# A change to a kernel

A Trainium2 kernel in raw Bass. Each change is traced through the code before it is run; then its result is given, and at the end why.

## The inputs

From the reference program:

~~~python
D_MODEL = 1024
BATCH = 1
SEQ = 512
DEPTH = 2
HEAD_DIM = 64
MEM_LEN = 256
NORM_EPS = 1e-6
Q_BLOCK = 128
NEG_INF = -1e30
FORCE_SCORE = 1e9
NSA_HEADS = 8
NSA_KV_HEADS = 2
NSA_GROUP = NSA_HEADS // NSA_KV_HEADS
NSA_CMP_LEN = 32
NSA_CMP_STRIDE = 16
NSA_SEL_LEN = 64
NSA_TOP_N = 8
NSA_WINDOW = 512
NSA_Q_BLOCK = 64
SWA_HEADS = 8
SWA_KV_HEADS = 2
SWA_GROUP = SWA_HEADS // SWA_KV_HEADS
SWA_WINDOW = 128
MLA_HEADS = 8
MLA_Q_RANK = 256
MLA_KV_RANK = 128
MLA_NOPE_DIM = 64
MLA_ROPE_DIM = 32
MLA_V_DIM = 64
ROPE_THETA = 10000.0
FOX_HEADS = 8
XA_HEADS = 4
N_BRANCH = 4
BRANCH_WIDTH = 512
D_FF = ((8 * D_MODEL + 3 * 256 - 1) // (3 * 256)) * 256
NSA_Q_COLS = NSA_HEADS * HEAD_DIM
NSA_KV_COLS = NSA_KV_HEADS * HEAD_DIM
SWA_Q_COLS = SWA_HEADS * HEAD_DIM
SWA_KV_COLS = SWA_KV_HEADS * HEAD_DIM
FOX_COLS = FOX_HEADS * HEAD_DIM
IN_COLS = sum(IN_SPLITS)
kernel_name = "hybrid_nsa_swa_mla_fox_gated_trunk"
~~~

The reference program's inputs, by name, type and shape:

~~~text
x: float32 [1, 512, 1024]
mem: float32 [1, 256, 1024]
positions: int32 [1, 512]
mix_norm_pre: float32 [2, 1024]
w_in: float32 [2, 1024, 4032]
nsa_cmp_w: float32 [2, 2, 32, 64, 64]
nsa_cmp_pe: float32 [2, 2, 32, 64]
swa_sinks: float32 [2, 8]
mla_q_norm: float32 [2, 256]
mla_w_q_up: float32 [2, 256, 768]
mla_kv_norm: float32 [2, 128]
mla_w_kv_up: float32 [2, 128, 1024]
fox_f_bias: float32 [2, 8]
w_branch: float32 [2, 4, 512, 1024]
w_gate: float32 [2, 4, 1024, 1024]
w_out: float32 [2, 1024, 1024]
mix_norm_post: float32 [2, 1024]
xa_norm_pre: float32 [2, 1024]
xa_mem_norm: float32 [2, 1024]
xa_w_q: float32 [2, 1024, 256]
xa_w_kv: float32 [2, 1024, 512]
xa_w_o: float32 [2, 256, 1024]
xa_norm_post: float32 [2, 1024]
ffn_norm_pre: float32 [2, 1024]
ffn_w_in: float32 [2, 1024, 5632]
ffn_w_out: float32 [2, 2816, 1024]
ffn_norm_post: float32 [2, 1024]
~~~

## The kernel

This version passes the check below. Parts that the changes do not touch are left out, as marked.

~~~python
import math
from contextlib import ExitStack
import concourse.bass as bass
import numpy as np
from concourse import mybir
from concourse.alu_op_type import AluOpType as ALU
F32 = mybir.dt.float32
F32R = mybir.dt.float32r
I32 = mybir.dt.int32
ACT = mybir.ActivationFunctionType
P = 128
S = 512
NT = S // P
D = 1024
KT = D // P
L = 2
M = 256
MT = M // P
EPS = 1e-6
HD = 64
H = 8
# ... lines 22 to 27 left out
ROT = 32
QR, KVR = 256, 128
BW = 512
NB = 4
FF = ((8 * D + 3 * 256 - 1) // (3 * 256)) * 256
FK = FF // P
# ... lines 34 to 43 left out
def offsets(parts):
    at, out = 0, {}
    for name, n in parts:
        out[name] = at
        at += n
# ... lines 49 to 59 stand in the diff
TURNS = [("v_cmp", 1), ("cmp", 32), ("v_sel", 1), ("sel", 32), ("v_win", 1), ("win", 32),
         ("v_swa", 1), ("swa", 32), ("v_mla", 4), ("mla", 32), ("v_fox", 4), ("fox", 32), ("v_xa", 2), ("xa", 16)]
# ... lines 62 to 68 left out
NORMS = [("mix_pre", KT), ("mlaq", 2), ("mlakv", 1), ("mix_post", KT), ("xa_pre", KT), ("xa_post", KT),
         ("ffn_pre", KT), ("ffn_post", KT)]
SQB, NSQ = offsets(NORMS)
# ... lines 72 to 81 stand in the diff
         ("ffn_post", KT), ("mlaq", QR // P), ("mlakv", KVR // P)]
GB, NG = offsets(GAINS)
# ... lines 84 to 86 left out
RESIDS = [("mix_post", KT), ("xa_post", KT), ("ffn_post", KT)]
RB, NRS = offsets(RESIDS)
# ... lines 89 to 93 left out
PJ_KV, PJ_N = 8, 16
TWO_PI = 2 * math.pi
MAGIC = 1.5 * 2.0 ** 23
def two_pi_parts():
    parts, rest = [], TWO_PI
    for _ in range(3):
        unit = 2.0 ** (math.floor(math.log2(rest)) - 6)
# ... lines 101 to 106 left out
        self.gate, self.filler, self.heads = gate, filler, heads
# ... lines 108 to 148 left out
FOX = Pass("fox", filler=whole("gate3"))
XA = Pass("xa", heads=XH)
def build(nc, x, mem, positions, mix_norm_pre, w_in, nsa_cmp_w, nsa_cmp_pe, swa_sinks, mla_q_norm, mla_w_q_up,
# ... lines 152 to 154 left out
    with ctx:
        def sb(name, shape, dt=F32, stack=ctx):
            return stack.enter_context(nc.sbuf_tensor(name, shape, dt))
        def sem(name):
            return ctx.enter_context(nc.semaphore(name))
        trunk = sb("trunk", [P, KT, S])
# ... lines 161 to 163 left out
        h_hi = sb("h_hi", [P, KT, S], F32R)
        h_lo = sb("h_lo", [P, KT, S], F32R)
        wide = sb("wide", [P, KT, S])
        ring = sb("ring", [P, RING, S])
        work, squares = ring[:, 0:2, :], ring[:, 2:4, :]
# ... lines 169 to 176 left out
        narrow = sb("narrow", [P, S])
        gains = sb("gains", [P, L * NG])
# ... lines 179 to 182 left out
        evac_scale = sb("evac_scale", [P, 2, 12])
# ... lines 184 to 204 left out
        mem_hat = nc.dram_tensor("mem_hat", (P, KT, M), F32, kind="Internal").ap()
        acc = [ctx.enter_context(nc.psum_tensor(f"acc{k}", [P, S], F32)) for k in range(2)]
# ... lines 207 to 219 left out
        with ExitStack() as st:
            p_hi = sb("p_hi", [P, 2, S], F32R, st)
            p_lo = sb("p_lo", [P, 2, S], F32R, st)
# ... lines 223 to 232 left out
            with ExitStack() as mix:
                proj = sb("proj", [P, PJ_N, S], F32, mix)
            with ExitStack() as cross:
                proj_x = sb("proj_x", [P, 6, S], F32, cross)
                m_hi = sb("m_hi", [P, KT, M], F32R, cross)
                m_lo = sb("m_lo", [P, KT, M], F32R, cross)
        with ExitStack() as st:
            a_hi = sb("a_hi", [P, FK, S], F32R, st)
            a_lo = sb("a_lo", [P, FK, S], F32R, st)
        wide_flat = wide[:, :, :].rearrange("p a b -> p (a b)")
        x_tok = wide_flat.rearrange("p (t d) -> p t d", t=NT)
# ... lines 244 to 254 stand in the diff
        turned_raw = [sem(f"turned_raw{k}") for k in range(2)]
        w_high = sem("w_high")
        w_ready = sem("w_ready")
        w_used = sem("w_used")
        part_ready = sem("part_ready")
        acc_free = [sem(f"acc_free{k}") for k in range(2)]
        q_high = sem("q_high")
# ... lines 262 to 276 left out
        head_done = sem("head_done")
        squared = sem("squared")
# ... lines 279 to 281 left out
        rstd_ready = sem("rstd_ready")
# ... lines 283 to 286 left out
        rbc_ready = sem("rbc_ready")
        split_in = sem("split_in")
        split_high = sem("split_high")
        split_ready = sem("split_ready")
        scaled_out = sem("scaled_out")
        trunk_new = sem("trunk_new")
        merged = sem("merged")
# ... lines 294 to 304 left out
        x_saved = sem("x_saved")
# ... lines 306 to 311 stand in the diff
        s_in = sem("s_in")
# ... lines 313 to 315 left out
        s_act = sem("s_act")
# ... lines 317 to 342 left out
        def unit_at(l, u, j):
# ... lines 344 to 349 stand in the diff
            eng.wait_ge(signal, due)
        def wait_chunk_read(eng, l, name, c):
            c += CB[name]
            wait_apart(eng, acc_free[c % 2], free_at(l, c, 1, 0) + 1)
        def wait_chunk(eng, l, name, k, j, n):
            q = SHAPE[name.rstrip("0123")][0]
            if n == q - 1:
                eng.wait_ge(w_used, unit_at(l, UB[name] + k, j) + 3)
            else:
                eng.wait_ge(part_ready, l * NPT + (2 * (q - 1)) * j + (PTB[name] + k * (q - 1) + n + 1))
        def units(eng, name, body, first=0, count=None):
            n = (dict(UNITS)[name] if count is None else count)
            if n // 2 > 1:
                with eng.Fori(0, n // 2) as j:
                    body(first, j)
                    body(first + 1, j)
            elif n // 2 == 1:
                body(first, 0)
                body(first + 1, 0)
            if n % 2:
                body(first + n - 1, 0)
        SHAPE = {"misc": (1, KT, P), "nsa": (1, KT, P), "swa": (1, KT, P), "mla": (1, KT, P), "fox": (1, KT, P),
# ... lines 372 to 377 left out
        def _(sp):
# ... lines 379 to 398 left out
            with sp.Fori(0, L) as l:
# ... lines 400 to 408 left out
                def w_cols(view, name, c0):
                    def body(k, j):
                        load(l, name, k, j, view[:, :, bass.ds(c0 + k * P + j * (2 * P), P)], KT, P)
                    units(sp, name, body)
# ... lines 413 to 425 left out
                for k in range(2):
                    u = UB["qup"] + k
                    sp.wait_ge(w_ready, unit_at(l, u, 0) + 1)
                    heads = slot(u, QR // P, 4 * P).rearrange("p k (h c) -> p k h c", h=4)
                    cols = q_up_v[l, :, :, k * 4 * (HD + ROT):(k + 1) * 4 * (HD + ROT)].rearrange(
                        "p k (h c) -> p k h c", h=4)
                    with nc.allow_non_contiguous_dma(reason="rotary halves, exchanged"):
# ... lines 433 to 437 left out
                        sp.dma_start(heads[:, 1, :, 0:HD + ROT], cols[:, 1, :, :]).then_inc(w_raw[u % 2], 16)
# ... lines 439 to 441 left out
                w_cols(w_in_v[l], "fox", C_FQ)
# ... lines 443 to 450 stand in the diff
                with sp.Fori(0, KT // 2) as c:
                    for half in range(2):
# ... lines 453 to 462 left out
        def _(pool):
# ... lines 464 to 528 left out
            def power(l, name):
                many = dict(NORMS)[name]
                for c in range(many - 1 if many == KT else 0):
                    sq = l * NSQ + (SQB[name] + c)
                    pool.wait_ge(squared, sq + 1)
                    if c == 0:
                        nc.gpsimd.tensor_tensor(square_sum[:, :], squares[:, 0, :], zero[:, 0:1].to_broadcast([P, S]),
                                                ALU.add).then_inc(summed, 1)
                    else:
                        pool.wait_ge(summed, sq + 2)
                        nc.gpsimd.tensor_tensor(square_sum[:, :], square_sum[:, :], squares[:, c % 2, :],
                                                ALU.add).then_inc(summed, 1)
                n = l * NNORM + NB_OF[name]
# ... lines 542 to 549 stand in the diff
                        a, b = kv * HD, (kv + 1) * HD
                        c, d = (1 - kv) * HD, (2 - kv) * HD
                        pool.memset(block_w[cv][a:b, :, c:d], 0.0).then_inc(blocks_zero, 1)
# ... lines 553 to 568 stand in the diff
            def split_high_part(l, u, j):
                act.wait_ge(w_raw[u % 2], raw_at(l, u, j))
                act.wait_ge(w_used, unit_at(l, u, j) + 1)
                nc.scalar.activation(w_hi[:, u % 2, :], w_f32[:, u % 2, :], ACT.Copy).then_inc(w_high, 1)
            def next_unit(l, name, k, j):
                split_high_part(l, UB[name] + k + 1, j)
            def evac(l, name, k, j, n, out_ap, in_ap=None, func=ACT.Copy, scale=1.0):
                q = SHAPE[name.rstrip("0123")][0]
                c = CB[name] + k * q + n
                wait_chunk(act, l, name, k, j, n)
                src = acc[c % 2][0:out_ap.shape[0], 0:out_ap.shape[-1]]
                nc.scalar.activation(out_ap, src, func, scale=scale).then_inc(acc_free[c % 2], 1)
            def project(l, name, to, scale=1.0, table=None):
                q = SHAPE[name][0]
                def body(k, j):
                    next_unit(l, name, k, j)
                    for n in range(q):
                        by = scale if table is None else evac_scale[:, table, bass.ds(2 * j + k, 1)]
                        evac(l, name, k, j, n, to(k * q + n, 2 * q * j), scale=by)
                units(act, name, body)
            def square_chunk(l, name, c, src, scale=1.0):
                sq = l * NSQ + SQB[name] + c
                act.wait_ge(summed, sq + (2 if c == 0 else 1))
                if c == 0:
                    act.wait_ge(rbc_ready, l * NNORM + (NB_OF[name] + 1))
                nc.scalar.activation(squares[:, c % 2, :], src, ACT.Square, scale=scale).then_inc(squared, 1)
# ... lines 595 to 604 stand in the diff
                nc.scalar.activation(dst, src, ACT.Copy).then_inc(turn_high, 1)
            def value_turns(l, name, count, rows, tiles):
# ... lines 607 to 707 left out
            nc.scalar.activation(cos_sin[r, :], ang[r, 1, :], ACT.Sin).then_inc(s_table, 1)
# ... lines 709 to 722 stand in the diff
                                     ACT.Tanh, scale=0.5).then_inc(ng_tanh, 1)
# ... lines 724 to 737 left out
                for k in range(2):
# ... lines 739 to 741 left out
                    for n in range(4):
                        c = 4 * k + n
                        act.wait_ge(rope, l * 12 + (6 + c))
                        nc.scalar.activation(proj[0:HD, c, :], acc[(CB["qup"] + c) % 2][0:HD, :], ACT.Copy,
                                             scale=-(HD + ROT) ** -0.5).then_inc(acc_free[(CB["qup"] + c) % 2], 1)
# ... lines 747 to 759 left out
                act.wait_ge(w_used, unit_at(l, UB["wout"], 0) + 2)
                for c in range(KT):
                    act.wait_ge(merged, l * NMG + (NMG - KT + c + 1))
# ... lines 763 to 802 stand in the diff
                    act.wait_ge(w_used, unit_at(l, UB["ffout"] + 3 * c + 2, 0) + 3)
                    square_chunk(l, "ffn_post", c, acc[ch % 2][:, :])
                    nc.scalar.activation(wide[:, c, :], acc[ch % 2][:, :], ACT.Copy).then_inc(acc_free[ch % 2], 1)
# ... lines 806 to 810 left out
        def _(pe):
# ... lines 812 to 826 left out
            def unit_terms(l, name, k, j, n0, n1, rhs, free=S):
                q, kts, width = SHAPE[name.rstrip("0123")]
                u = UB[name] + k
                per = 3 * kts
                for n in range(n0, n1):
                    m, r = divmod(n, per)
                    c = CB[name] + k * q + m
                    if n == 0:
                        pe.wait_ge(w_ready, unit_at(l, u, j) + 3)
                    if r == 0:
                        pe.wait_ge(acc_free[c % 2], free_at(l, c, q, j))
                    cols = P if name == "misc" else q * width
                    product(acc[c % 2][0:width, 0:free], weights(u, kts, cols, r // 3, m * width, width), rhs(r // 3),
                            r, per, w_used if m == q - 1 else part_ready)
            def whole_unit(l, name, k, j, rhs, free=S):
                q, kts, _ = SHAPE[name.rstrip("0123")]
                unit_terms(l, name, k, j, 0, 3 * q * kts, rhs, free)
            def h_rhs(kt):
# ... lines 845 to 847 left out
            def token_columns(bank, src, sem_):
                for i in range(NT):
# ... lines 850 to 856 stand in the diff
                    pe.wait_ge(summed, at + 1)
                    token_columns(PART_SUMS, square_sum, part_sums)
# ... lines 859 to 872 stand in the diff
                    wait_apart(pe, turn_ready, l * NTN + n + (t + 1))
# ... lines 874 to 945 left out
            def when_split(l, name, rhs):
                waited = set()
                def of_chunk(kt):
                    if kt not in waited:
                        pe.wait_ge(split_ready, l * NSP + (SPB[name] + kt + 1))
# ... lines 951 to 968 stand in the diff
            pe.wait_ge(s_rows, 16 * (2 * len(GAINS) + KVH + 4))
            nc.tensor.transpose(turn[0][:, 0:L * NG], gain_rows[:, :], ident[0:L * NG, 0:L * NG])
            nc.tensor.transpose(turn[0][:, P:P + L * 2 * CMP_LEN], pe_rows[:, :], ident[:, :]).then_inc(s_pe, 1)
# ... lines 972 to 991 left out
                ins.then_inc(s_mem_turned, 1)
# ... lines 993 to 1001 stand in the diff
                    ins = nc.tensor.transpose(SUMS[:, t * 3 * H:(t + 1) * 3 * H], narrow[g, t * P:(t + 1) * P],
                                              ident[g, g])
                ins.then_inc(ng_turned, 1)
                for cv in range(2):
# ... lines 1006 to 1010 left out
                    pe.wait_ge(acc_free[c % 2], free_at(l, c, 1, 0))
                    for n in range(CMP_LEN):
                        ins = nc.tensor.matmul(acc[c % 2][:, 0:NCP], block_w[cv][:, n, :], block_in[cv][:, n, :],
                                               start=(n == 0), stop=(n == CMP_LEN - 1))
# ... lines 1015 to 1020 stand in the diff
                        nc.tensor.transpose(bank[0:NCP, 0:P], vc_feat, ident[:, :]).then_inc(turned, 1)
                def chunk_values(name, chunk, tiles=NT, buf=proj):
# ... lines 1023 to 1053 left out
                for c in range(KT):
                    if c == 0:
# ... lines 1056 to 1074 stand in the diff
                    pe.wait_ge(acc_free[ch % 2], free_at(l, ch, 1, 0))
                    for k, kts in enumerate(FF_UNITS):
                        u = UB["ffout"] + 3 * c + k
                        pe.wait_ge(w_ready, unit_at(l, u, 0) + 3)
                        for kt in range(kts):
                            if c == 0:
                                pe.wait_ge(split_ready, l * NSP + (SPB["ffa"] + kt0 + kt + 1))
                            for m in range(3):
                                ins = product(acc[ch % 2][:, :], weights(u, kts, P, kt, 0, P),
                                              (a_hi[:, kt0 + kt, :], a_lo[:, kt0 + kt, :]), n, 3 * FK)
                                n += 1
# ... lines 1086 to 1092 stand in the diff
                    pe.wait_ge(s_act, KT + n - 1)
                for c in range(NT):
                    ins = nc.tensor.transpose(turn[n % 2][:, c * P:(c + 1) * P],
                                              trunk[:, half * NT + c, t * P:(t + 1) * P], ident[:, :])
                ins.then_inc(s_pe, 1)
# ... lines 1098 to 1104 stand in the diff
            dve.sem_inc(biased, CREDIT)
            dve.sem_inc(turn_ready, CREDIT)
            dve.sem_inc(head_done, CREDIT)
            def split_rest(l, u, j):
                dve.wait_ge(w_high, unit_at(l, u, j) + 1)
                nc.vector.tensor_tensor(w_lo[:, u % 2, :], w_f32[:, u % 2, :], w_hi[:, u % 2, :].bitcast(F32),
                                        ALU.subtract).then_inc(w_ready, 1)
            def next_unit(l, name, k, j):
# ... lines 1113 to 1119 stand in the diff
                    dve.wait_ge(part_sums, l * (NNORM - 1) + PART_OF[name] + 1)
                    nc.vector.tensor_scalar(mean_part[:, :], PART_SUMS[:, 0:NT], 1.0 / width, EPS, ALU.mult,
# ... lines 1122 to 1127 stand in the diff
                    nc.vector.scalar_tensor_tensor(mean_sq[:, :], SUMS[:, 0:NT], 1.0 / width, mean_part[:, :], ALU.mult,
                                                   ALU.add).then_inc(ms_ready, 1)
                else:
                    nc.vector.tensor_scalar(mean_sq[:, :], SUMS[:, 0:NT], 1.0 / width, EPS, ALU.mult,
                                            ALU.add).then_inc(ms_ready, 1)
                dve.sem_inc(summed, 1)
                dve.wait_ge(rstd_ready, at)
                nc.vector.tensor_copy(rstd_hi[:, :], rstd[:, :]).then_inc(rstd_high, 1)
# ... lines 1136 to 1148 stand in the diff
                            dve.wait_ge(split_ready, l * NSP + (SPB[name] + c - 1))
                        nc.vector.scalar_tensor_tensor(work[:, c % 2, :], src(c), gain(l, name, c), RBC[:, :], ALU.mult,
# ... lines 1151 to 1172 stand in the diff
                nc.vector.tensor_tensor(dst, bank, high.bitcast(F32), ALU.subtract).then_inc(turn_ready, 1)
            def value_turns(l, name, count, rows, tiles):
                for n in range(count):
                    bank = turn[(TB[name] + n) % 2][0:rows, 0:tiles * P].rearrange("p (t f) -> p t f", t=tiles)
                    at = (slice(0, rows), slice(0, tiles), slice(n * P, (n + 1) * P))
# ... lines 1178 to 1299 left out
            def project(l, name):
                units(dve, name, lambda k, j: next_unit(l, name, k, j))
# ... lines 1302 to 1378 left out
            nc.vector.scalar_tensor_tensor(t, a, -1.0, a, ALU.mult, ALU.max).then_inc(s_dve, 1)
            dve.wait_ge(s_dve, n + 2)
# ... lines 1381 to 1389 stand in the diff
                nc.vector.memset(vc_feat[:, NC:NCP], 0.0)
                wait_chunk_read(dve, l, "nsa", 9)
                for cv in range(2):
                    src = proj[:, PJ_K["cmp"] + cv, :]
                    for n in range(2):
                        nc.vector.tensor_copy(block_in[cv][:, n * CMP_STRIDE:(n + 1) * CMP_STRIDE, 0:NC],
                                              src[:, n * CMP_STRIDE:n * CMP_STRIDE + NC * CMP_STRIDE].rearrange(
# ... lines 1397 to 1402 stand in the diff
                    if cv == 0:
# ... lines 1404 to 1437 left out
                at = l * 9
# ... lines 1439 to 1457 left out
                attend(l, FOX, ("v_fox", 4, P, NT))
# ... lines 1459 to 1503 stand in the diff
        "xa_norm_pre", "xa_mem_norm", "xa_w_q", "xa_w_kv", "xa_w_o", "xa_norm_post", "ffn_norm_pre", "ffn_w_in",
# ... lines 1505 to 1518 left out
~~~

## The check

Each version is built for the chip and then run in the instruction-level simulator with its race detector on. The run must end, and the outputs must be finite and agree with the reference within bounds. A version can fail by a data race, a semaphore race, a deadlock, NaN or inf, wrong values, a read of memory that it has not written, or a refusal by the build. The simulator fills memory that was never written with NaN and refuses most reads of bytes that still belong to an earlier tile.

## Change 1, to the kernel above

~~~diff
--- before.py
+++ after.py
@@ -49,11 +49,11 @@
     return out, at
 UNITS = [("misc", 1), ("nsa", 10), ("gate0", 8), ("swa", 6), ("br0", 4), ("gate1", 8), ("mla", 3), ("br1", 4),
          ("qup", 2), ("kvup", 2), ("gate2", 8), ("br2", 4), ("fox", 12), ("gate3", 8), ("br3", 4), ("wout", 8),
-         ("xq", 2), ("xkv", 4), ("xo", 2), ("ffin", 2 * FK), ("ffout", 3 * KT)]
+         ("xkv", 4), ("xq", 2), ("xo", 2), ("ffin", 2 * FK), ("ffout", 3 * KT)]
 UB, NU = offsets(UNITS)
 CHUNKS = [("misc", 1), ("nsa", 10), ("cmp", 2), ("gate0", 8), ("swa", 6), ("br0", 8), ("gate1", 8), ("mla", 3),
           ("br1", 8), ("qup", 8), ("kvup", 8), ("gate2", 8), ("br2", 8), ("fox", 12), ("gate3", 8), ("br3", 8),
-          ("wout", 8), ("xq", 2), ("xkv", 4), ("xo", 8), ("ffin", 2 * FK), ("ffout", KT)]
+          ("wout", 8), ("xkv", 4), ("xq", 2), ("xo", 8), ("ffin", 2 * FK), ("ffout", KT)]
 CB, NCH = offsets(CHUNKS)
 PASSES = [("cmp", 8), ("sel", 8), ("win", 8), ("swa", 8), ("mla", 8), ("fox", 8), ("xa", XH)]
 HB, NHD = offsets(PASSES)
@@ -72,10 +72,10 @@
 NB_OF = {name: i for i, (name, _) in enumerate(NORMS)}
 NNORM = len(NORMS)
 PART_OF = {name: i for i, name in enumerate(name for name, n in NORMS if n > 1)}
-SPLITS = [("mix_pre", KT), ("mlaq", 2), ("mlakv", 1), ("merged", KT), ("xa_pre", KT), ("mem", KT), ("ffn_pre", KT),
-          ("ffa", FK)]
+SPLITS = [("mix_pre", KT), ("mix_norm", KT), ("mlaq", 2), ("mlakv", 1), ("merged", KT), ("mem", KT), ("xa_pre", KT),
+          ("ffn_pre", KT), ("ffa", FK)]
 SPB, NSP = offsets(SPLITS)
-SPLIT_INS = [("mix_pre", KT), ("mlaq", 2), ("mlakv", 1), ("xa_pre", KT), ("mem", KT), ("ffn_pre", KT)]
+SPLIT_INS = [("mix_norm", KT), ("mlaq", 2), ("mlakv", 1), ("mem", KT)]
 SIB, NSI = offsets(SPLIT_INS)
 assert NU % 2 == 0 and NCH % 2 == 0 and NTN % 2 == 0 and NHD % 2 == 0, (NU, NCH, NTN, NHD)
 GAINS = [("mix_pre", KT), ("mix_post", KT), ("xa_pre", KT), ("mem", KT), ("xa_post", KT), ("ffn_pre", KT),
@@ -244,11 +244,13 @@
         block_w = [wide_flat.rearrange("p (l e) -> p l e", l=CMP_LEN), block_wv]
         block_in = [proj[:, c:c + 2, :].rearrange("p a b -> p (a b)").rearrange("p (l c) -> p l c", l=CMP_LEN)
                     for c in (14, 12)]
-        m_f32 = wide_flat[:, 0:KT * M].rearrange("p (k m) -> p k m", k=KT)
+        m_f32 = [half[:, :, :].bitcast(F32).rearrange("p a b -> p (a b)").rearrange("p (k m) -> p k m", k=KT // 2)
+                 for half in (p_hi, p_lo)]
         y_nsa = proj[:, 11:15, :]
         vc_feat = proj[:, 10, 0:NCP]
         logit, cum, exp_neg, softplus = (proj[0:H, 12 + n, :] for n in range(4))
         PART_SUMS = turn[0]
+        rstd_rows = squares[:, 0, :]
         SUMS, RBC = scores[0], scores[1]
         w_raw = [sem(f"w_raw{k}") for k in range(2)]
         misc_raw = sem("misc_raw")
@@ -306,6 +308,9 @@
         x_back = sem("x_back")
         mem_back = sem("mem_back")
         ff_tanh = sem("ff_tanh")
+        ff_gated = sem("ff_gated")
+        ff_product = sem("ff_product")
+        rows_copied = sem("rows_copied")
         s_scale = sem("s_scale")
         s_slot = sem("s_slot")
         s_const = sem("s_const")
@@ -344,6 +349,10 @@
             return l * NU + 2 * j + u
         def free_at(l, c, q, j):
             return l * (NCH // 2) + q * j + (c // 2 + 1)
+        def trunk_at(l, name, c):
+            return l * NRS + KT + (RB[name] + c + 1)
+        def rows_at(l, name):
+            return l * 3 + ("mix_pre", "xa_pre", "ffn_pre").index(name) + 1
         def wait_apart(eng, signal, value):
             due = eng.to_reg(value)
             eng.wait_ge(s_const, 7)
@@ -443,8 +452,8 @@
                 gate(3)
                 branch(3)
                 w_cols(out_v[l], "wout", 0)
+                w_cols(xkv_v[l], "xkv", 0)
                 w_cols(xq_v[l], "xq", 0)
-                w_cols(xkv_v[l], "xkv", 0)
                 units(sp, "xo", lambda k, j: load(l, "xo", k, j, xo_v[l, :, :, k * 512:(k + 1) * 512], 2, 512))
                 units(sp, "ffin", lambda k, j: load(l, "ffin", k, j, ff_in_v[l, :, :, bass.ds(k * FF + j * P, P)],
                                                     KT, P))
@@ -542,8 +551,10 @@
                 wait_apart(pool, ms_ready, n + 1)
                 pool.tensor_tensor(rstd[:, :], mean_sq[:, :], half_neg[:, :], ALU.pow).then_inc(rstd_ready, 1)
             with pool.Fori(0, L) as l:
+                power(l, "mix_pre")
+                wait_apart(pool, rstd_ready, l * NNORM + (NB_OF["mix_pre"] + 1))
                 pool.wait_ge(s_act, KT)
-                wait_apart(pool, trunk_new, l * NRS + 1)
+                wait_apart(pool, trunk_new, l * NRS + KT)
                 pool.dma_start(x_spill, trunk[:, :, :]).then_inc(x_saved, 16)
                 for cv in range(2):
                     for kv in range(KVH):
@@ -553,16 +564,14 @@
                         pool.dma_start(block_w[cv][a:b, :, a:b],
                                        nsa_cmp_w[l, cv].rearrange("n d e -> d n e")).then_inc(blocks_in[cv], 16)
                 wait_apart(pool, blocks_zero, l * 4 + 4)
-                power(l, "mix_pre")
                 power(l, "mlaq")
                 power(l, "mlakv")
+                wait_apart(pool, head_done, l * NHD + (HB["fox"] + H + 2))
+                for n in range(2):
+                    pool.dma_start(m_f32[n], mem_hat[:, n * KT // 2:(n + 1) * KT // 2, :]).then_inc(mem_back, 16)
                 wait_apart(pool, split_ready, l * NSP + SPB["merged"] + KT)
                 pool.dma_start(trunk[:, :, :], x_spill).then_inc(x_back, 16)
-                power(l, "mix_post")
-                power(l, "xa_pre")
-                wait_apart(pool, trunk_new, l * NRS + (RB["mix_post"] + KT + 1))
-                pool.dma_start(m_f32, mem_hat).then_inc(mem_back, 16)
-                for name in ("xa_post", "ffn_pre", "ffn_post"):
+                for name in ("mix_post", "xa_pre", "xa_post", "ffn_pre", "ffn_post"):
                     power(l, name)
         @block.scalar
         def _(act):
@@ -595,10 +604,13 @@
             def split_chunk(l, name, c, dst, src):
                 act.wait_ge(split_in, l * NSI + (SIB[name] + c + 1))
                 nc.scalar.activation(dst, src, ACT.Copy).then_inc(split_high, 1)
-            def norm_split(l, name, before):
-                act.wait_ge(w_used, unit_at(l, UB[before], 0) + 2)
-                for c in range(KT):
-                    split_chunk(l, name, c, h_hi[:, c, :], work[:, c % 2, :])
+            def gained_chunk(l, name, c):
+                nc.scalar.activation(h_hi[:, c, :], trunk[:, c, :], ACT.Copy,
+                                     scale=gains[:, bass.ds(l * NG + (GB[name] + c), 1)]).then_inc(split_high, 1)
+                square_chunk(l, name, c, trunk[:, c, :])
+            def copy_rows(l, name):
+                act.wait_ge(rbc_ready, l * NNORM + (NB_OF[name] + 2))
+                nc.scalar.activation(rstd_rows, RBC[:, :], ACT.Copy).then_inc(rows_copied, 1)
             def turn_high_part(l, name, n, k, dst, src):
                 t = l * NTN + n + (TB[name] + k)
                 act.wait_ge(turned, t + 3)
@@ -709,14 +721,17 @@
             with act.Fori(0, L) as l:
                 act.wait_ge(misc_raw, l * 64 + 64)
                 split_high_part(l, 0, 0)
+                next_unit(l, "misc", 0, 0)
+                act.wait_ge(s_act, KT)
+                act.wait_ge(w_used, unit_at(l, UB["misc"], 0) + 2)
                 for c in range(KT):
-                    act.wait_ge(trunk_new, l * NRS + 1)
-                    act.wait_ge(s_act, KT)
-                    square_chunk(l, "mix_pre", c, trunk[:, c, :])
-                norm_split(l, "mix_pre", "misc")
-                next_unit(l, "misc", 0, 0)
-                evac(l, "misc", 0, 0, 0, narrow[:, :])
-                project(l, "nsa", lambda c, r_: proj[:, bass.ds(r_ + c, 1), :], table=0)
+                    act.wait_ge(trunk_new, l * NRS + (c + 1))
+                    gained_chunk(l, "mix_pre", c)
+                copy_rows(l, "mix_pre")
+                units(act, "nsa", lambda k, j: next_unit(l, "nsa", k, j))
+                act.wait_ge(w_used, unit_at(l, UB["gate0"], 0) + 2)
+                for c in range(KT):
+                    split_chunk(l, "mix_norm", c, h_hi[:, c, :], work[:, c % 2, :])
                 act.wait_ge(ng_turned, l + 1)
                 act.wait_ge(s_act, KT)
                 nc.scalar.activation(gate_tanh[:, :, :], SUMS[:, 0:NT * 3 * H].rearrange("p (t g) -> p t g", t=NT),
@@ -763,40 +778,44 @@
                     nc.scalar.activation(h_hi[:, c, :], trunk[:, c, :], ACT.Copy).then_inc(split_high, 1)
                 for c in range(KT):
                     next_unit(l, "wout", c, 0)
+                    split_chunk(l, "mem", c, m_hi[:, c, :], work[:, c % 2, 0:M])
                     out_chunk(l, "wout", c, 0, 0, 0.5, "mix_post", c)
-                for c in range(KT):
-                    act.wait_ge(trunk_new, l * NRS + (RB["mix_post"] + c + 2))
-                    square_chunk(l, "xa_pre", c, trunk[:, c, :])
-                norm_split(l, "xa_pre", "xq")
+                for k in range(4):
+                    next_unit(l, "xkv", k, 0)
+                    if k == 3:
+                        for c in range(2):
+                            act.wait_ge(trunk_new, trunk_at(l, "mix_post", c))
+                            gained_chunk(l, "xa_pre", c)
+                    evac(l, "xkv", k, 0, 0, proj_x[:, 2 + k, 0:M])
                 next_unit(l, "xq", 0, 0)
-                for c in range(KT):
-                    split_chunk(l, "mem", c, m_hi[:, c, :], work[:, c % 2, 0:M])
-                evac(l, "xq", 0, 0, 0, proj_x[:, 0, :], scale=-(HD ** -0.5))
+                for c in range(2, KT):
+                    act.wait_ge(trunk_new, trunk_at(l, "mix_post", c))
+                    gained_chunk(l, "xa_pre", c)
+                copy_rows(l, "xa_pre")
                 next_unit(l, "xq", 1, 0)
-                evac(l, "xq", 1, 0, 0, proj_x[:, 1, :], scale=-(HD ** -0.5))
-                project(l, "xkv", lambda c, r_: proj_x[:, bass.ds(r_ + (2 + c), 1), 0:M])
                 attend(l, XA, ("v_xa", 2, P, MT))
                 for c in range(KT):
                     if c % 4 == 0:
                         next_unit(l, "xo", c // 4, 0)
                     out_chunk(l, "xo", c // 4, 0, c % 4, 1.0, "xa_post", c)
+                next_unit(l, "ffin", 0, 0)
+                act.wait_ge(w_used, unit_at(l, UB["ffin"], 0) + 2)
                 for c in range(KT):
-                    act.wait_ge(trunk_new, l * NRS + (RB["xa_post"] + c + 2))
-                    square_chunk(l, "ffn_pre", c, trunk[:, c, :])
-                norm_split(l, "ffn_pre", "ffin")
-                def ff(j, last=False):
-                    next_unit(l, "ffin", 0, j)
+                    act.wait_ge(trunk_new, trunk_at(l, "xa_post", c))
+                    gained_chunk(l, "ffn_pre", c)
+                copy_rows(l, "ffn_pre")
+                def ff(j):
                     c = CB["ffin"]
-                    wait_chunk(act, l, "ffin", 0, j, 0)
-                    act.wait_ge(split_ready, l * NSP + j + SPB["ffa"])
-                    nc.scalar.activation(work[:, 0, :], acc[c % 2][:, :], ACT.Tanh, scale=0.5).then_inc(ff_tanh, 1)
+                    act.wait_ge(acc_free[c % 2], free_at(l, c, 1, j) + 1)
+                    nc.scalar.activation(work[:, 1, :], work[:, 0, :], ACT.Tanh, scale=0.5).then_inc(ff_tanh, 1)
                     next_unit(l, "ffin", 1, j)
-                    act.wait_ge(acc_free[(c + 1) % 2], free_at(l, c + 1, 1, j) + 1)
+                    act.wait_ge(ff_product, l * FK + j + 1)
                     nc.scalar.activation(a_hi[:, bass.ds(j, 1), :], work[:, 0, :], ACT.Copy).then_inc(split_high, 1)
+                    next_unit(l, "ffin", 2, j)
                 with act.Fori(0, FK) as j:
                     ff(j)
                 for c in range(KT):
-                    for n in range(3):
+                    for n in range(c == 0, 3):
                         if c < KT - 1 or n < 2:
                             next_unit(l, "ffout", 3 * c + n, 0)
                     ch = CB["ffout"] + c
@@ -850,7 +869,7 @@
                     ins = nc.tensor.matmul(bank[:, i:i + 1], src[:, i * P:(i + 1) * P], ones[:, 0:1],
                                            start=True, stop=True)
                 ins.then_inc(sem_, 1)
-            def spread_rstd(l, name):
+            def early_sums(l, name):
                 n = dict(NORMS)[name]
                 at = l * NSQ + (SQB[name] + n)
                 if n == KT:
@@ -859,14 +878,37 @@
                 elif n == 2:
                     pe.wait_ge(squared, at - 1)
                     token_columns(PART_SUMS, squares[:, 0, :], part_sums)
-                pe.wait_ge(squared, at)
+            def last_sums(l, name):
+                n = dict(NORMS)[name]
+                pe.wait_ge(squared, l * NSQ + (SQB[name] + n))
                 token_columns(SUMS, squares[:, (n - 1) % 2, :], token_sums)
+            def spread_rows(l, name):
                 pe.wait_ge(rstd_split, l * NNORM + NB_OF[name] + 1)
                 for i in range(NT):
                     for m, part in enumerate((rstd_hi, rstd_lo)):
                         ins = nc.tensor.matmul(RBC[:, i * P:(i + 1) * P], part[:, i:i + 1].to_broadcast([P, P]),
                                                ident_r[:, :], start=(m == 0), stop=(m == 1))
                 ins.then_inc(rbc_ready, 1)
+            def spread_rstd(l, name):
+                early_sums(l, name)
+                last_sums(l, name)
+                spread_rows(l, name)
+            def climb(l, name, first, second):
+                def terms(unit, kt):
+                    if kt == 0 or unit is first:
+                        pe.wait_ge(split_ready, l * NSP + (SPB[name] + kt + 1))
+                    unit_terms(l, *unit, 0, 3 * kt, 3 * kt + 3, h_rhs)
+                lag = 2
+                for kt in range(KT):
+                    if kt == KT - 1:
+                        early_sums(l, name)
+                        last_sums(l, name)
+                    terms(first, kt)
+                    if kt >= lag:
+                        terms(second, kt - lag)
+                for kt in range(KT - lag, KT):
+                    terms(second, kt)
+                spread_rows(l, name)
             def turn_bank(l, name, n, k):
                 t = TB[name] + k
                 if name in ("v_cmp", "v_mla"):
@@ -951,18 +993,9 @@
                     waited.add(kt)
                     return rhs(kt)
                 return of_chunk
-            def project(l, name, rhs=h_rhs, free=S, after=None):
-                count = dict(UNITS)[name]
-                if after is None:
-                    units(pe, name, lambda k, j: whole_unit(l, name, k, j, rhs, free))
-                    return
-                whole_unit(l, name, 0, 0, when_split(l, after, rhs), free)
-                if count > 1:
-                    whole_unit(l, name, 1, 0, rhs, free)
-                if count > 2:
-                    with pe.Fori(0, count // 2 - 1) as j:
-                        whole_unit(l, name, 2, j, rhs, free)
-                        whole_unit(l, name, 3, j, rhs, free)
+            def project(l, name, rhs=h_rhs, free=S, first=0):
+                units(pe, name, lambda k, j: whole_unit(l, name, k, j, rhs, free), first,
+                      dict(UNITS)[name] - first)
             def wait_split(l, name, n):
                 wait_apart(pe, split_ready, l * NSP + SPB[name] + n)
             pe.wait_ge(s_const, 7)
@@ -993,9 +1026,8 @@
             pe.wait_ge(s_act, KT)
             pe.wait_ge(s_dve, 4)
             with pe.Fori(0, L) as l:
-                spread_rstd(l, "mix_pre")
-                project(l, "misc", after="mix_pre")
-                project(l, "nsa")
+                climb(l, "mix_pre", ("misc", 0), ("nsa", 0))
+                project(l, "nsa", first=1)
                 wait_chunk_read(pe, l, "misc", 0)
                 g = slice(R_G, R_G + 3 * H)
                 for t in range(NT):
@@ -1015,6 +1047,7 @@
                     ins.then_inc(part_ready, 1)
                 wait_chunk_read(pe, l, "cmp", 1)
                 wait_apart(pe, ng_tanh, l + 1)
+                wait_split(l, "mix_norm", KT)
                 def block_values(first, last):
                     for n in range(first, last):
                         bank = turn_bank(l, "v_cmp", 0, n)
@@ -1056,19 +1089,25 @@
                         whole_unit(l, "wout", c, 0, when_split(l, "merged", h_rhs))
                     else:
                         whole_unit(l, "wout", c, 0, h_rhs)
-                spread_rstd(l, "mix_post")
-                spread_rstd(l, "xa_pre")
-                project(l, "xq", after="xa_pre")
+                def memory_keys(k):
+                    whole_unit(l, "xkv", k, 0, lambda kt: (m_hi[:, kt, :], m_lo[:, kt, :]), M)
+                early_sums(l, "mix_post")
                 wait_split(l, "mem", KT)
-                project(l, "xkv", lambda kt: (m_hi[:, kt, :], m_lo[:, kt, :]), free=M)
-                wait_chunk_read(pe, l, "xkv", 3)
+                memory_keys(0)
+                last_sums(l, "mix_post")
+                memory_keys(1)
+                spread_rows(l, "mix_post")
+                memory_keys(2)
+                memory_keys(3)
+                climb(l, "xa_pre", ("xq", 0), ("xq", 1))
+                wait_chunk_read(pe, l, "xq", 1)
                 attend(l, XA, (chunk_values("v_xa", PJ_V["xa"], MT, proj_x), 2))
                 pe.wait_ge(head_done, l * NHD + NHD + 2)
                 for c in range(KT):
                     unit_terms(l, "xo", c // 4, 0, 6 * (c % 4), 6 * (c % 4) + 6, y_rhs)
                 spread_rstd(l, "xa_post")
-                spread_rstd(l, "ffn_pre")
-                project(l, "ffin", after="ffn_pre")
+                climb(l, "ffn_pre", ("ffin", 0), ("ffin", 1))
+                project(l, "ffin", first=2)
                 for c in range(KT):
                     ch = CB["ffout"] + c
                     n = kt0 = 0
@@ -1086,7 +1125,7 @@
                         ins.then_inc(w_used, 1)
                         kt0 += kts
                 spread_rstd(l, "ffn_post")
-            pe.wait_ge(trunk_new, L * NRS + 1)
+            pe.wait_ge(trunk_new, L * NRS + KT)
             for n in range(2 * NT):
                 t, half = divmod(n, 2)
                 if n >= 2:
@@ -1098,7 +1137,7 @@
         @block.vector
         def _(dve):
             dve.sem_inc(w_ready, CREDIT)
-            dve.sem_inc(trunk_new, 1)
+            dve.sem_inc(trunk_new, KT)
             dve.sem_inc(rope, 1)
             dve.sem_inc(acc_free[0], 1)
             dve.sem_inc(acc_free[1], 1)
@@ -1113,7 +1152,7 @@
                 split_rest(l, UB[name] + k + 1, j)
             def gain(l, name, c):
                 return gains[:, bass.ds(l * NG + (GB[name] + c), 1)]
-            def rstd_rows(l, name, width):
+            def row_stats(l, name, width, between=()):
                 n = dict(NORMS)[name]
                 at = l * NNORM + NB_OF[name] + 1
                 if n > 1:
@@ -1122,6 +1161,8 @@
                                             ALU.add).then_inc(mean_parted, 1)
                     if n < KT:
                         dve.sem_inc(summed, 1)
+                if between:
+                    next_unit(l, *between[0], 0)
                 dve.wait_ge(token_sums, at)
                 if n > 1:
                     dve.wait_ge(mean_parted, l * (NNORM - 1) + PART_OF[name] + 1)
@@ -1136,13 +1177,15 @@
                 dve.wait_ge(rstd_high, at)
                 nc.vector.tensor_tensor(rstd_lo[:, :], rstd[:, :], rstd_hi[:, :].bitcast(F32),
                                         ALU.subtract).then_inc(rstd_split, 1)
+                if between:
+                    next_unit(l, *between[1], 0)
                 dve.wait_ge(rbc_ready, at + 1)
             def rest_of_chunk(l, name, c, dst, src, high):
                 dve.wait_ge(split_high, l * NSP + (SPB[name] + c + 1))
                 nc.vector.tensor_tensor(dst, src, high.bitcast(F32), ALU.subtract).then_inc(split_ready, 1)
             def norm(l, name, width, src, hi, lo):
                 n = dict(NORMS)[name]
-                rstd_rows(l, name, width)
+                row_stats(l, name, width)
                 for c in range(n + 1):
                     if c < n:
                         if c > 1:
@@ -1151,22 +1194,35 @@
                                                        ALU.mult).then_inc(split_in, 1)
                     if c > 0:
                         rest_of_chunk(l, name, c - 1, lo(c - 1), work[:, (c - 1) % 2, :], hi(c - 1))
-            def h_norm(l, name):
-                norm(l, name, D, lambda c: trunk[:, c, :], lambda c: h_hi[:, c, :], lambda c: h_lo[:, c, :])
-            def add_to_trunk(l, name, phase):
-                rstd_rows(l, name, D)
+            def gained_rest(l, name, c):
+                dve.wait_ge(split_high, l * NSP + (SPB[name] + c + 1))
+                nc.vector.scalar_tensor_tensor(h_lo[:, c, :], trunk[:, c, :], gain(l, name, c), h_hi[:, c, :].bitcast(F32),
+                                               ALU.mult, ALU.subtract).then_inc(split_ready, 1)
+            def scaled_chunk(l, name, c):
+                if c > 1:
+                    dve.wait_ge(trunk_new, trunk_at(l, name, c - 2))
+                nc.vector.scalar_tensor_tensor(work[:, c % 2, :], wide[:, c, :], gain(l, name, c), RBC[:, :],
+                                               ALU.mult, ALU.mult).then_inc(scaled_out, 1)
+            def added_chunk(l, name, c):
+                dve.wait_ge(scaled_out, l * NRS + (RB[name] + c + 1))
+                nc.vector.tensor_tensor(trunk[:, c, :], trunk[:, c, :], work[:, c % 2, :], ALU.add).then_inc(trunk_new, 1)
+            def add_to_trunk(l, name, phase, pre=None, between=()):
                 wait_chunk_read(dve, l, phase, KT - 1)
-                for c in range(KT + 1):
-                    at = l * NRS + (RB[name] + c)
+                for c in range(KT + 1 if pre is None else KT + 2):
                     if c < KT:
-                        if c > 1:
-                            dve.wait_ge(trunk_new, at)
-                        nc.vector.scalar_tensor_tensor(work[:, c % 2, :], wide[:, c, :], gain(l, name, c), RBC[:, :],
-                                                       ALU.mult, ALU.mult).then_inc(scaled_out, 1)
-                    if c > 0:
-                        dve.wait_ge(scaled_out, at)
-                        nc.vector.tensor_tensor(trunk[:, c - 1, :], trunk[:, c - 1, :], work[:, (c - 1) % 2, :],
-                                                ALU.add).then_inc(trunk_new, 1)
+                        scaled_chunk(l, name, c)
+                    if 0 < c <= KT:
+                        added_chunk(l, name, c - 1)
+                    if pre is not None and c > 1:
+                        gained_rest(l, pre, c - 2)
+                    for at, unit in between:
+                        if at == c:
+                            next_unit(l, *unit, 0)
+            def by_rows(l, name, k, j, n, dst, by):
+                c = CB[name] + k * SHAPE[name][0] + n
+                wait_chunk(dve, l, name, k, j, n)
+                nc.vector.scalar_tensor_tensor(dst, acc[c % 2][:, :], by, rstd_rows, ALU.mult,
+                                               ALU.mult).then_inc(acc_free[c % 2], 1)
             def turn_rest(l, name, n, k, dst, bank, high):
                 t = l * NTN + n + (TB[name] + k)
                 dve.wait_ge(turn_high, t + 1)
@@ -1381,9 +1437,17 @@
             nc.vector.tensor_scalar(t, t, -1.0, math.pi / 2, ALU.mult, ALU.add).then_inc(s_reduced, 1)
             with dve.Fori(0, L) as l:
                 split_rest(l, 0, 0)
-                h_norm(l, "mix_pre")
-                project(l, "misc")
-                project(l, "nsa")
+                for c in range(KT):
+                    gained_rest(l, "mix_pre", c)
+                    if c == 1:
+                        next_unit(l, "misc", 0, 0)
+                row_stats(l, "mix_pre", D)
+                dve.wait_ge(rows_copied, rows_at(l, "mix_pre"))
+                by_rows(l, "misc", 0, 0, 0, narrow[:, :], 1.0)
+                def heads(k, j):
+                    next_unit(l, "nsa", k, j)
+                    by_rows(l, "nsa", k, j, 0, proj[:, bass.ds(2 * j + k, 1), :], evac_scale[:, 0, bass.ds(2 * j + k, 1)])
+                units(dve, "nsa", heads)
                 wait_chunk_read(dve, l, "misc", 0)
                 rotate_key(l)
                 nc.vector.memset(kg32[:, :, NC:NCP], 0.0)
@@ -1397,6 +1461,14 @@
                                                   "p (c n) -> p n c", n=CMP_STRIDE)).then_inc(blocks_tok, 1)
                     nc.vector.tensor_copy(block_in[cv][:, :, NC],
                                           cmp_pe[:, bass.ds(l * (2 * CMP_LEN) + cv * CMP_LEN, CMP_LEN)]).then_inc(blocks_tok, 1)
+                for c in range(KT + 1):
+                    if c < KT:
+                        if c > 1:
+                            dve.wait_ge(split_ready, l * NSP + (SPB["mix_norm"] + c - 1))
+                        nc.vector.scalar_tensor_tensor(work[:, c % 2, :], trunk[:, c, :], gain(l, "mix_pre", c), RBC[:, :],
+                                                       ALU.mult, ALU.mult).then_inc(split_in, 1)
+                    if c > 0:
+                        rest_of_chunk(l, "mix_norm", c - 1, h_lo[:, c - 1, :], work[:, (c - 1) % 2, :], h_hi[:, c - 1, :])
                 for cv in range(2):
                     c = CB["cmp"] + cv
                     dve.wait_ge(part_ready, l * NPT + (cv + 1))
@@ -1459,45 +1531,54 @@
                 branch(l, 3)
                 for c in range(KT):
                     rest_of_chunk(l, "merged", c, h_lo[:, c, :], trunk[:, c, :], h_hi[:, c, :])
-                project(l, "wout")
-                dve.wait_ge(x_back, l * 16 + 16)
-                add_to_trunk(l, "mix_post", "wout")
-                h_norm(l, "xa_pre")
-                next_unit(l, "xq", 0, 0)
-                dve.wait_ge(mem_back, l * 16 + 16)
+                dve.wait_ge(mem_back, l * 32 + 32)
                 for c in range(KT + 1):
                     if c < KT:
+                        next_unit(l, "wout", c, 0)
                         dve.wait_ge(split_ready, l * NSP + (SPB["mem"] + c - 1))
-                        nc.vector.tensor_scalar(work[:, c % 2, 0:M], m_f32[:, c, :], gain(l, "mem", c), None,
+                        nc.vector.tensor_scalar(work[:, c % 2, 0:M], m_f32[c // 4][:, c % 4, :], gain(l, "mem", c), None,
                                                 ALU.mult).then_inc(split_in, 1)
                     if c > 0:
                         rest_of_chunk(l, "mem", c - 1, m_lo[:, c - 1, :], work[:, (c - 1) % 2, 0:M], m_hi[:, c - 1, :])
+                dve.wait_ge(x_back, l * 16 + 16)
+                row_stats(l, "mix_post", D, (("xkv", 0), ("xkv", 1)))
+                add_to_trunk(l, "mix_post", "wout", "xa_pre", ((1, ("xkv", 2)), (2, ("xkv", 3)), (3, ("xq", 0))))
+                row_stats(l, "xa_pre", D)
+                dve.wait_ge(rows_copied, rows_at(l, "xa_pre"))
+                for n in range(2):
+                    by_rows(l, "xq", n, 0, 0, proj_x[:, n, :], -(HD ** -0.5))
                 next_unit(l, "xq", 1, 0)
-                project(l, "xkv")
                 wait_chunk_read(dve, l, "xkv", 3)
                 attend(l, XA, ("v_xa", 2, P, MT))
                 project(l, "xo")
-                add_to_trunk(l, "xa_post", "xo")
-                h_norm(l, "ffn_pre")
+                next_unit(l, "ffin", 0, 0)
+                row_stats(l, "xa_post", D)
+                add_to_trunk(l, "xa_post", "xo", "ffn_pre")
+                row_stats(l, "ffn_pre", D)
+                wait_apart(dve, rows_copied, rows_at(l, "ffn_pre"))
                 def ff(j):
                     c = CB["ffin"]
-                    next_unit(l, "ffin", 0, j)
+                    gate, up = acc[c % 2], acc[(c + 1) % 2]
+                    w = work[:, 0, :]
+                    wait_chunk(dve, l, "ffin", 0, j, 0)
+                    nc.vector.tensor_tensor(w, gate[:, :], rstd_rows, ALU.mult).then_inc(acc_free[c % 2], 1)
+                    next_unit(l, "ffin", 1, j)
                     dve.wait_ge(ff_tanh, l * FK + j + 1)
-                    nc.vector.scalar_tensor_tensor(work[:, 0, :], work[:, 0, :], 1.0, acc[c % 2][:, :], ALU.add,
-                                                   ALU.mult).then_inc(acc_free[c % 2], 1)
-                    next_unit(l, "ffin", 1, j)
+                    nc.vector.scalar_tensor_tensor(w, work[:, 1, :], 1.0, w, ALU.add, ALU.mult).then_inc(ff_gated, 1)
                     wait_chunk(dve, l, "ffin", 1, j, 0)
-                    dve.wait_ge(acc_free[c % 2], free_at(l, c, 1, j) + 1)
-                    nc.vector.scalar_tensor_tensor(work[:, 0, :], work[:, 0, :], 0.5, acc[(c + 1) % 2][:, :], ALU.mult,
-                                                   ALU.mult).then_inc(acc_free[(c + 1) % 2], 1)
+                    dve.wait_ge(ff_gated, l * FK + j + 1)
+                    nc.vector.scalar_tensor_tensor(w, w, 0.5, up[:, :], ALU.mult, ALU.mult).then_inc(acc_free[(c + 1) % 2], 1)
+                    dve.wait_ge(acc_free[(c + 1) % 2], free_at(l, c + 1, 1, j) + 1)
+                    nc.vector.tensor_tensor(w, w, rstd_rows, ALU.mult).then_inc(ff_product, 1)
+                    next_unit(l, "ffin", 2, j)
                     dve.wait_ge(split_high, l * NSP + j + (SPB["ffa"] + 1))
                     a = a_hi[:, bass.ds(j, 1), :]
-                    nc.vector.tensor_tensor(a_lo[:, bass.ds(j, 1), :], work[:, 0, :], a.bitcast(F32),
-                                            ALU.subtract).then_inc(split_ready, 1)
+                    nc.vector.tensor_tensor(a_lo[:, bass.ds(j, 1), :], w, a.bitcast(F32), ALU.subtract).then_inc(split_ready, 1)
                 with dve.Fori(0, FK) as j:
                     ff(j)
-                for n in range(3 * KT - 1):
+                for n in range(1, 3 * KT - 1):
                     next_unit(l, "ffout", n, 0)
+                row_stats(l, "ffn_post", D)
                 add_to_trunk(l, "ffn_post", "ffout")
 _INS = ["x", "mem", "positions", "mix_norm_pre", "w_in", "nsa_cmp_w", "nsa_cmp_pe", "swa_sinks", "mla_q_norm",
         "mla_w_q_up", "mla_kv_norm", "mla_w_kv_up", "fox_f_bias", "w_branch", "w_gate", "w_out", "mix_norm_post",
~~~

### Trace

1. Hunks in order.
- UNITS and CHUNKS put xkv (4) before xq (2).
- SPLITS gains mix_norm and moves mem before xa_pre. SPLIT_INS becomes mix_norm, mlaq, mlakv, mem.
- m_f32 moves from wide to p_hi and p_lo. rstd_rows is squares[:, 0, :].
- New semaphores: ff_gated, ff_product, rows_copied. New helpers: trunk_at, rows_at.
- SP loads xkv before xq. Pool moves the mix_pre power first, reads mem_hat in two DMAs, and waits for trunk_new at KT.
- Scalar: gained_chunk, copy_rows, mix_norm split, mem splits inside wout, new ff.
- PE: climb interleaves two units; memory keys come before xq.
- Vector: row_stats, gained_rest, by_rows, mix_norm loop, new ff; trunk_new credit is KT.

2. Does every counter match its new order? split_high per layer is mix_pre 8, mix_norm 8, mlaq 2, mlakv 1, merged 8, mem 8, xa_pre 8, ffn_pre 8, ffa 22. That is the SPLITS order, and Vector's split_ready follows it. split_in is given by mix_norm, mlaq, mlakv and mem only, as SPLIT_INS says. rows_copied gets three increments a layer, and `rows_at` is l*3 + 1..3. trunk_new: NRS = 24, credit 8. In layer 1 chunk c waits for 24 + c + 1, which is 8 + 16 + c + 1, chunk c of ffn_post. `trunk_at` adds the same 8. An unseen line that waits on trunk_new cannot be judged.

3. Mix_pre start. Scalar splits units 0 and 1, then waits `w_used` at unit 0 + 2, meaning all earlier units done with credit 2, so h_hi is free. At l=1 unit 1's wait is NU+2, the same point. Vector gives w_ready for unit 1 after gained_rest(1). PE climb wants nsa0 first at kt=2, so it is met. At kt=7 early_sums needs Pool's adds 0..6, which depend only on Scalar's squares. Misc ends before nsa0, so w_used rises in unit order. The two accumulations are in acc[0] and acc[1]; the sums are in turn[0] and scores[0]. No shared bank.

4. Are gains written before gained_chunk reads them on Scalar at l=0? The writer is in left-out lines. Scalar's last prologue step writes cos_sin from ang, and Vector's `s_reduced` increment is its last prologue instruction. The writer and the wait between them are not printed, so nothing printed shows a break.

5. rstd_rows aliases squares[:, 0]. copy_rows writes it after rbc_ready, which follows Pool's add c=6, the last reader of that half; PE's last chunk is squares[:, 1]. Its readers are by_rows and the two products of the ff loop that take rstd_rows. The next norm's square 0 comes later: mlaq after later projections, xa_post after attention whose queries Vector produced, ffn_post after Scalar's `ff_product` wait for j=21. Ordered in each case.

6. PE `project(first=1)` on nsa: count 9, four trips of units 1+2j and 2+2j, then unit 9. free_at adds j per bank. ffin: first=2, count 42, 21 trips, ending at unit 43. Scalar's ff(j) splits ffin 2+2j and 3+2j; j=21 splits ffout 0 and 1, and `range(c == 0, 3)` starts with ffout 2. Vector's `range(1, 3 * KT - 1)` agrees.

7. mix_norm. h_hi is rewritten after `w_used` at gate0 + 2, so the nsa readers are finished; h_lo follows split_high. RBC is still needed from scores[1]. PE writes only acc and SUMS before `wait_split(l, "mix_norm", KT)`. Scalar blocks on split_in while Vector does rotate_key and the block copies. rotate_key is not printed; the visible lines need nothing from gate_tanh. x_spill only reads trunk.

8. m_f32: 4 x 256 = 1024 words fit p_hi's 2 x 512. Pool waits head_done at HB["fox"] + H + 2, all fox heads past the credit. Two DMAs give 32, and Vector waits l*32 + 32, the full count the Trainium skill's DMA page asks for. XA overwrites p_hi only after queries that follow the mem loop. m_hi and m_lo share the mix stack's bytes with proj, but Scalar writes m_hi, and Vector m_lo behind it, after all `merged` waits, when branch 3 is finished.

9. Cycle check, wout to xq. Vector trip c gives wout c+1's low part and split_in c; Scalar takes split_in c before out_chunk c, so neither needs the other's later step. PE early_sums, memory_keys(0), last_sums: w_ready for xkv1 comes from between[0], before token_sums is awaited. xkv2 comes from between[1], after Scalar has evacuated xkv0. xkv3 is at c=1. At c=2 Vector adds chunk 1, then gained_rest(0). Scalar at k=3 needs xkv2 done, chunk 0 and rbc_ready for mix_post, all available. At c=3 xq1's high part follows evac of xkv3, whose weights were ready at c=1. Then xa_pre climbs, with acc freed by Scalar. No cycle.

10. add_to_trunk with pre runs c = 0..9: added 0..7 at 1..8, gained_rest 0..7 at 2..9. RBC's next writer waits for rstd_split, which Vector gives after the whole loop.

11. The ff loop. Vector writes w from the gate and raises acc_free; Scalar waits free_at + 1 and writes work[:, 1]; ff_tanh orders Vector's read. ff_gated, acc_free of the up bank and ff_product cover each read after write on w. Scalar copies w to a_hi, and Vector waits for split_high before the next w. One access has no wait: a_lo(j) reads w on Vector, and `nc.vector.tensor_tensor(w, gate[:, :], rstd_rows, ALU.mult)` of j+1 overwrites it. Its w_used wait depends on weights readied before a_lo, not on split_ready. By contrast `scaled_chunk` waits trunk_new for exactly such a reuse. Is it a hazard? It is a write after an earlier read in a strict FIFO engine. The Trainium skill's VectorE page reports stale data for a read after a write, and says a following op normally starts only when the pipe is empty; it names no overtaking of reads by a later write. Whether the detector orders this pair is not settled, so doubt stays.

12. Operands: by_rows reads one PSUM tensor and one SBUF tensor, with a [P,1] or immediate scalar; ff's ops likewise have one PSUM input. The [P,1,S] destination beside [P,S] inputs has the form the earlier a_lo subtraction used. Algebra: (w0(1+tanh)) * 0.5 * up * rstd, with w0 already scaled, is the gated product with both factors normalised. Misc and nsa are scaled by rstd after the product, so their values stand.

13. Weighing: counts, parities, cycles and aliases close. The riskiest new access is w's reuse across ff trips, closed for Scalar by the split_high wait and for Vector only by its own order. Next is gains at l=0, whose writer is unseen. The forecast is that it passes, with a data race as the main alternative.

Verdict before the run: it passes the check (chance of passing: 64 in 100).

### Result

The version failed with a data race.

~~~text
RaceCondition: Single-core race (core 0)
WRITE(proj_x) without proper synchronization with prior op READ(proj_x) which is Activation instruction #781, but this WRITE is only synchronized with Activation instructions through #778.
Prior Instruction I-4418 : ACT Activation out=[dt.float32r@q_hi_set:[[1024, 128], [1, 512]]] in=[dt.float32@proj_x_set:[[3072, 128], [1, 512]], 0, 1, 0] func=ActivationFunctionType.Copy  update:S[q_high]++1
Current Instruction I-17818 : DVE TensorScalarPtr wait:S[w_used]>=R[DVE_tmp_17815] out=[dt.float32@proj_x_set:[[3072, 128], [1, 512]]] in=[dt.float32@acc0_set:[[512, 128], [1, 512]], -0.125, dt.float32@ring_set+1024:[[2048, 128], [1, 512]]] op0=AluOpType.mult reverse0=False op1=AluOpType.mult reverse1=False apply_transpose=False is_tensor_scalar_addr=False is_scalar_tensor_tensor=True is_tensor_tensor_scan=False negate_second_output=False  update:S[acc_free0]++1
~~~

## Trying a fix

The prior READ is Scalar's #781, which copies proj_x's first chunk into q_hi. The current WRITE is Vector's `by_rows` for xq unit 0 (acc0, -0.125, rstd rows from ring), which knows Scalar only through #778. The change moved the xq evacuation from Scalar to Vector. Scalar now runs `copy_rows`, `next_unit(l, "xq", 1, 0)` and `attend(l, XA, ...)` with no printed wait for Vector's queries. #778 is likely `copy_rows`, so the query copy can run first and read old bytes. A repair can hold Scalar until both xq chunks are written. Acc_free[1] of xq chunk 1 says so, since Vector writes chunk 0 before it; PE already waits on it. The nsa heads need nothing: `split_in` of mix_norm follows them.

~~~diff
--- before.py
+++ after.py
@@ -794,4 +794,5 @@
                 copy_rows(l, "xa_pre")
                 next_unit(l, "xq", 1, 0)
+                wait_chunk_read(act, l, "xq", 1)
                 attend(l, XA, ("v_xa", 2, P, MT))
                 for c in range(KT):
~~~

The wait puts Scalar's query copies after both `by_rows` writes. It closes no cycle: of Scalar, PE's xq product and Vector's two writes need only what it has issued before it, such as the weights, the xa_pre splits and `copy_rows`. It adds no increment, so no count moves. What remains is a second fault later in the layer, in the new feed-forward loop or in left-out attention lines, that this stop hid. Chance of passing: 77 in 100.

The patched version failed with a data race.

~~~text
RaceCondition: Single-core race (core 0)
WRITE(ring) without proper synchronization with prior op READ(ring) which is DVE instruction #1605, but this WRITE is only synchronized with DVE instructions through #1603.
Prior Instruction I-18352 : DVE TensorTensor out=[dt.float32r@a_lo_set:R[DVE_tmp_18359][[11264, 128], [1, 512]]] in=[dt.float32@ring_set:[[2048, 128], [1, 512]], dt.float32@a_hi_set:R[DVE_tmp_18357][[11264, 128], [1, 512]]] op=AluOpType.subtract  update:S[split_ready]++1
Current Instruction I-18323 : DVE TensorTensor wait:S[w_used]>=R[DVE_tmp_18320] out=[dt.float32@ring_set:[[2048, 128], [1, 512]]] in=[dt.float32@acc0_set:[[512, 128], [1, 512]], dt.float32@ring_set+1024:[[2048, 128], [1, 512]]] op=AluOpType.mult  update:S[acc_free0]++1
~~~

### A second try, on top of the first

The first fault is gone: proj_x is no longer named, and a second race that it hid shows. The prior READ is Vector's #1605, `a_lo` of trip j, which reads `work[:, 0, :]` (ring offset 0). The current WRITE is the gate product of trip j+1, which knows Vector only through #1603, likely `ff_product`. Its w_used wait rests on weights split before `a_lo`. Trace step 11 left this pair in doubt; the detector wants a wait even within one engine. The change set it off: it made Vector the first writer of w and dropped Scalar's `split_ready` wait. Vector must wait for `split_ready` at l * NSP + j + SPB["ffa"] before the gate product, as `scaled_chunk` does with trunk_new. After the loop, ffn_post's sums follow PE's waits for every ffa split.

~~~diff
--- before.py
+++ after.py
@@ -1562,4 +1562,5 @@
                     gate, up = acc[c % 2], acc[(c + 1) % 2]
                     w = work[:, 0, :]
+                    dve.wait_ge(split_ready, l * NSP + j + SPB["ffa"])
                     wait_chunk(dve, l, "ffin", 0, j, 0)
                     nc.vector.tensor_tensor(w, gate[:, :], rstd_rows, ALU.mult).then_inc(acc_free[c % 2], 1)
~~~

At trip j the wait counts every split through a_lo of j-1, all issued earlier by Vector itself, so it cannot deadlock; at j=0 it counts only splits before ffa. It is the count Scalar waited for in the old loop. The other accesses to w are each covered by ff_tanh, ff_gated, acc_free, ff_product or split_high. The remaining risk is a fault in the second layer or in the values, which no run has reached so far. Chance of passing: 80 in 100.

The patched version passed the check.

With both patches the version passes, so the two waits cure both races. The first also holds all of Scalar's `attend` until both query chunks are written; the second gives up starting the next gate product before `a_lo` completes. That nsa needs nothing agrees with the run, and the printed order bears it out for Scalar. The reading "likely" of #778 rests on left-out lines of `attend`. The try's "which no run has reached so far" agrees with both messages, though neither names the layer. The patched version was not run on a chip.

## Why change 1 failed

Program order on one engine orders nothing on another: the Trainium skill's overview page says that the engines synchronise only through semaphores. Before the change Scalar wrote both query chunks itself. PE waited on their `acc_free` before xkv reused the banks, and Scalar waited on `w_used` for xkv, so the writes were complete. On a chip Scalar could split stale bytes into the queries (not run).

The second rule is the detector's: an overwrite after a read needs a wait or an explicit drain even within one engine, here Vector. Scalar's `act.wait_ge(split_ready, l * NSP + j + SPB["ffa"])` supplied it in the old loop. Nothing shown says that a chip lets the later write overtake the read.

The trace in hindsight. Step 5 leaned on "attention whose queries Vector produced", which took a data dependency for an order. Its conclusion about `rstd_rows` is not what failed, since PE waits for xq's chunk 1 before its own `attend`. Step 8's "queries that follow the mem loop" holds: before `attend`, Scalar waits for `trunk_new` and `rbc_ready`, which rest on Vector work after that loop. No step asked which wait makes Scalar's query copy follow `by_rows`, though the removed `evac` lines showed that the writer had changed engine. Step 9's acc "freed by Scalar" is true of the banks that the xa_pre climb takes over from xkv, but the step stopped before asking who evacuates xq and who must wait for it.

Step 11 named the reuse of `w` across ff trips and left it in doubt; step 13 then called it closed by Vector's "own order". The second run failed there once the first race was mended, so for the check that order is not enough.

The nsa projection moved to Vector in the same way and got no new wait. Scalar's `split_in` waits for mix_norm, which Vector meets after its nsa evacuations, order Scalar's later reads.

To carry over. When a change moves a buffer's writer to another engine, list every reader left on the old engine and find, for each, the semaphore wait, direct or through another engine, that the new writer's completion meets. The `w_used` count shows that PE has finished, not that the result has been evacuated. Where a loop reuses a buffer, look also for the wait between the last read of one trip and the first write of the next, even on one engine.
